# A change to a kernel

A Trainium2 kernel in raw Bass. Each change is traced through the code before it is run; then its result is given, and at the end why.

## The inputs

From the reference program:

~~~python
D_MODEL = 1024
BATCH = 1
SEQ = 256
DEPTH = 2
CHUNK = 64
HEAD_DIM = 64
ROT_DIM = HEAD_DIM // 4
ROPE_THETA = 500000.0
N_HEADS_A = 6
N_HEADS_B = 5
N_HEADS_C = 5
WIDTH_A = N_HEADS_A * HEAD_DIM
WIDTH_B = N_HEADS_B * HEAD_DIM
WIDTH_C = N_HEADS_C * HEAD_DIM
MIX_WIDTH = WIDTH_A + WIDTH_B + WIDTH_C
IDX_HEADS = 8
IDX_DIM = 64
TOPK_MAX = 256
PREV_CHUNKS = 8
BAND = (PREV_CHUNKS + 1) * CHUNK
REL_CLIP = 128
Q_BLOCK = 128
N_BRANCH = 3
FFN_HIDDEN = -(-8 * D_MODEL // (3 * 256)) * 256
RMS_EPS = 1e-6
FORGET_BIAS_LO = 2.0
FORGET_BIAS_HI = 6.0
SPLIT_SIZES = (WIDTH_A, WIDTH_A, WIDTH_A, IDX_HEADS * IDX_DIM, IDX_DIM, IDX_HEADS,
               3 * WIDTH_B, 3 * WIDTH_C, N_HEADS_C, N_BRANCH * D_MODEL)
IN_WIDTH = sum(SPLIT_SIZES)
N_MIXERS = 2
MOBA_HEADS = 16
MOBA_BLOCK = 256
MOBA_TOPK = 3
MOBA_Q_CHUNK = 32
DIL_GROUPS = ((128, 1), (512, 4), (2048, 16))
DIL_HEADS_PER_GROUP = 4
DIL_HEADS = DIL_HEADS_PER_GROUP * len(DIL_GROUPS)
DIL_BLOCK = 128
def setup_inputs(seed=0):
    out = dict(first_inputs(seed))
    for name, value in second_inputs(seed + 1).items():
        if name != "x":
            out[name + "_2"] = value
    return out
def setup_inputs(seed=0):
    import zlib
    import numpy as np
    out = dict(_drawn_inputs(seed))
    spreads = {}
    factors = {'ada_b': 3.32, 'norm1_g': 3.155}
    for name, (base, spread) in spreads.items():
        noise = np.random.default_rng([zlib.crc32(name.encode()), seed]).standard_normal(out[name].shape)
        drawn = base * np.exp(spread * noise) if base else spread * noise
        out[name] = __import__('jax').numpy.asarray(drawn.astype(out[name].dtype))
    for name, factor in factors.items():
        out[name] = (out[name] * factor).astype(out[name].dtype)
    return out
~~~

## The kernel

This version passes the check below. Parts that the changes do not touch are left out, as marked.

~~~python
from contextlib import ExitStack
import numpy as np
import concourse.bass as bass
from concourse import mybir
F32 = mybir.dt.float32
F32R = mybir.dt.float32r
I32 = mybir.dt.int32
ALU = mybir.AluOpType
ACT = mybir.ActivationFunctionType
AX_X = mybir.AxisListType.X
P = 128
S = 256
NT = S // P
D = 1024
KT = D // P
CW = 512
DEPTH = 2
DH = 64
# ... lines 19 to 75 left out
def constants():
# ... lines 77 to 93 left out
    at, cols = {}, 0
    for name, a in parts:
        at[name] = (cols, cols + a.shape[1])
# ... lines 97 to 100 left out
        self.sem, self.name, self.known, self.new = sem, name, book[0], book[1]
        self.count = 0
    def mark(self, event):
        self.count += 1
        self.new[self.name, event] = self.count
        return 1
    def at(self, event):
        return self.known[self.name, event] if self.known else 1
# ... lines 109 to 117 left out
            u["tiles"] = [[(k, (k - k0) // step)] for k in order]
# ... lines 119 to 122 left out
    def chunk(key, src, row0, ktiles, col0, ncols, steps=None):
# ... lines 124 to 128 left out
            u["tiles"] = [[(k0 + i, i)] for i in range(n)] if steps is None else steps[k0 // UNIT_K]
# ... lines 130 to 150 left out
        return dict(key=("ada", l, c), kind="ada", units=units, bank=FIRST_BANK.get((l, c), c % 2))
# ... lines 152 to 213 left out
        for cc, b in BRANCHES:
# ... lines 215 to 218 left out
        for cc in range(D // CW):
# ... lines 220 to 234 left out
        for cc in range(1 if l + 1 < DEPTH else 0, D // CW):
# ... lines 236 to 243 left out
        for cc in range(2):
# ... lines 245 to 249 left out
        for cc in range(2):
# ... lines 251 to 276 left out
def program(nc, ctx, dram, out, cat, book):
# ... lines 278 to 307 left out
    X, _ = place("x_rows", [P, NT, D])
    O, o_at = place("o_rows", [P, NT, D])
    HT, turned_at = place("turned", [P, KT, 2, S], F32R)
    SUM_LO, _ = place("sum_low", [P, 2, CW], F32R)
    ONES_R, _ = place("ones_rounded", [P, P], F32R)
    ONES = ONES_R[:, :].bitcast(F32)
    RAW, _ = place("raw_units", [P, NR, UNIT_K, CW])
    HI_, _ = place("hi_units", [P, NH, UNIT_K, CW], F32R)
    LO, _ = place("lo_units", [P, NH, UNIT_K, CW], F32R)
    VEC, _ = place("row_vectors", [P, NV, CW])
    PROJ, union = place("proj_rows", [P, NT, PROJ_W])
    GATES, gates_at = place("gate_rows", [P, NT, 3 * D])
    ADA_G, _ = place("ada_units", [P, NG, UNIT_K, CW], at=gates_at)
    ADA_P, _ = place("ada_units_3", [P, NPR, UNIT_K, CW], at=union)
    assert NPR * UNIT_K * CW <= NT * PROJ_W
    AT, _ = place("turned_wide", [P, DFF // P, 2, S], F32R, at=union)
    TG, _ = place("ffn_tanh", [P, 2, NT, CW], at=union + FFN // P * 2 * S * 4)
    RT, _ = place("mlp_relu", [P, 2, NT, CW], at=union + DFF // P * 2 * S * 4)
# ... lines 326 to 328 left out
    MOD, mod_at = place("mod_rows", [P, 6 * D], at=-(-one_end // 64) * 64)
    SUM_HI, _ = place("mod_rounded", [P, 6 * D], F32R, at=mod_at)
    ADA_U, _ = place("ada_units_4", [P, NU, UNIT_K, CW], at=mod_at + 6 * CW * 4)
    FIRST, _ = place("first_biases", [P, 4 * CW], at=turned_at + 4 * 2 * S * 4)
    free_at = [mod_at]
    def in_mod(name, shape):
        t, at = place(name, shape, at=free_at[0])
# ... lines 336 to 342 left out
    QKV, _ = place("qkv_rows", [P, NT, 3 * D], at=union)
    RTMP, _ = place("rotary_tmp", [P, 2, CW], at=union + DFF // P * 2 * S * 4)
# ... lines 345 to 348 left out
    SM, _ = place("scores", [P, 3, 3 * P])
# ... lines 350 to 352 left out
    WHOLE, _ = place("branch_turned", [P, 4, 2, S], F32R, at=o_at)
    MIXED, _ = place("mixed_turned", [P, 2, 2, S], F32R, at=mb_at)
    assert 4 * 2 * S * 4 <= NT * D * 4 and mb_at + 2 * 2 * S * 4 <= cm_at
    BT = [WHOLE[:, 0], WHOLE[:, 1], MIXED[:, 0], MIXED[:, 1], WHOLE[:, 2], WHOLE[:, 3]]
    ADA_M, _ = place("ada_units_2", [P, NC, UNIT_K, CW], at=pt_at)
    assert pt_at + NC * UNIT_K * CW * 4 <= cm_at + HC * 3 * P * 4
    n_early, n_const = cat["inv"][1], cat["dil0"][0]
    CON, _ = place("constants", [P, n_const])
    DILM, _ = place("dilated_masks", [P, 3, S], at=cm_at)
    SMALL, _ = place("small", [P, 420])
    SQ = SM[:, :, :].rearrange("p a b -> p (a b)")[:, 0:NT * CW].rearrange("p (t n) -> p t n", t=NT)
    POS, _ = place("positions_int", [P, NT], I32)
    RB, _ = place("rel_rows", [DEPTH * HB, 2 * REL + 1], at=cm_at)
    RE, _ = place("rel_extended", [DEPTH * HB, 3 * P], at=cm_at + 2048)
# ... lines 367 to 384 left out
    BANK = [ctx.enter_context(nc.psum_tensor(f"bank{i}", [P, CW], F32)) for i in range(8)]
    SB_ = (4, 5)
    TQ, TP = 6, 7
# ... lines 388 to 391 left out
    HALF = DIL_H // 2
# ... lines 393 to 406 left out
              "rows": [sem(f"ada_in_3_{i}") for i in range(NPR)], "upper": [sem(f"ada_in_4_{i}") for i in range(NU)],
# ... lines 408 to 421 left out
    drained = signal("drained")
# ... lines 423 to 425 left out
    rows = signal("rows")
    act_side = signal("act_side")
# ... lines 428 to 467 left out
    def freed_by(vec):
# ... lines 469 to 471 left out
        if what in ("norm1_g", "norm2_g"):
            return drained, ("ada", ix[0], ix[1] + (2 if what == "norm1_g" else 8))
        if what in ("ada_b", "b_in", "b_gate"):
            return drained, ({"ada_b": "ada", "b_in": "proj", "b_gate": "gate"}[what], *ix)
# ... lines 476 to 480 left out
    def _(sp):
        sp.dma_start(COND, dram["c"].rearrange("b (p k) -> (b p) k", p=P)).then_inc(c_in, 16)
        sp.dma_start(CON[:, 0:n_early], dram["constants"][:, 0:n_early]).then_inc(const_in, 16)
        for item in stream:
            if item["kind"] == "vec":
                n = item["index"]
                if n >= NV:
                    signal_, event = freed_by(vectors[n - NV])
                    sp.wait_ge(signal_.sem, signal_.at(event))
                (name, *ix), col0, ncols = item["src"]
                a = dram[name]
                row = (a[ix[0]:ix[0] + 1, :] if ix else a.rearrange("(a n) -> a n", a=1))[:, col0:col0 + ncols]
                sp.dma_start(VEC[:, n % NV, 0:ncols], row.to_broadcast([P, ncols])).then_inc(vec_in[n % NV], 16)
                continue
            old = item["evicts"]
            if old is not None and old["kind"] == "w":
                sp.wait_ge(lo_ready.sem, lo_ready.at((old["index"], old["n"] - 1)))
            elif old is not None:
                sp.wait_ge(ada_done_by(old).sem, ada_done_by(old).at(old["index"]))
# ... lines 500 to 506 stand in the diff
                    sp.dma_start(CON[:, n_early:n_const], dram["constants"][:, n_early:n_const]).then_inc(late_const_in, 16)
                if (l, c, i) == (0, 2, 2):
                    sp.dma_start(X[:, :, :], dram["x"][0].rearrange("(t p) d -> p t d", p=P)).then_inc(x_in, 16)
                src = dram["ada_w"][l].rearrange("(p k) n -> p k n", p=P)[:, i * UNIT_K:(i + 1) * UNIT_K, c * CW:(c + 1) * CW]
                sp.dma_start(ada_raw(item), src).then_inc(ada_in[item["home"]][item["slot"]], 16)
            else:
                if item["src"][0] == "tiles":
# ... lines 514 to 521 left out
                if key == dil_at:
                    sp.wait_ge(masked.sem, masked.at((DEPTH - 1, HI + HB + HC - 1)))
                    a0, b0 = cat["dil0"][0], cat["dil2"][1]
                    sp.dma_start(DILM[:, :, :], dram["constants"][:, a0:b0].rearrange("p (g k) -> p g k", g=3)).then_inc(dil_in, 16)
                sp.dma_start(RAW[:, item["slot"], 0:n, 0:ncols], a).then_inc(raw_in[item["slot"]], 16)
        for t in range(NT):
            if t == 0:
                sp.wait_ge(rows.sem, rows.at(("h", ("end2", 1), 0, 1)))
            else:
                sp.wait_ge(vec_used.sem, vec_used.at(("ln_mlp_b", 1, 1)))
            sp.dma_start(out[0, t * P:(t + 1) * P, :], X[:, t, :]).then_inc(out_in, 16)
        sp.wait_ge(out_in, 16 * NT)
    @block.gpsimd
    def _(pool):
        def gain_rows(half):
            pool.wait_ge(x_in, 16)
            g = vec_ready(pool, ("norm1_g", 0, half))
            cols = slice(half * CW, (half + 1) * CW)
# ... lines 540 to 544 left out
        def modulation_sum(u):
            pool.wait_ge(ada_in["mod"][0], 16 * (u["turn"] + 1))
            total = MOD[:, u["c"] * CW:(u["c"] + 1) * CW]
            for k in range(UNIT_K):
# ... lines 549 to 551 left out
                if kt:
                    ins.then_inc(pool_chain.sem, pool_chain.mark(("scaled", u["c"], kt)))
                    pool.wait_ge(pool_chain.sem, pool_chain.at(("scaled", u["c"], kt)))
# ... lines 555 to 561 left out
        def first_weights():
            n, n2 = HALF * NT, 2 * NT
# ... lines 564 to 569 left out
            pool.wait_ge(act_side.sem, act_side.at(("group_exp", 0)))
# ... lines 571 to 603 left out
    def _(pe):
        todo = [c for c in chunks]
        def pair_free(c):
            what, i, *half = c["before"]
            if half == [1] and what in ("wo", "mo") or c["before"] == ("ffo", 1, 1):
                pe.wait_ge(vec_used.sem, vec_used.at(("final_g", 1) if what == "ffo" else ({"wo": "ln_mix_b", "mo": "ln_mlp_b"}[what], i, 1)))
                return
            if what == "mit":
                pe.wait_ge(rows.sem, rows.at(("sum", i, half[0] + 1)))
# ... lines 613 to 618 stand in the diff
            else:
                pe.wait_ge(drained.sem, drained.at(c["before"]))
        def unit(c, i, A, tiles=range(NT), only=None, amid=None):
            u = c["units"][i]
            if i == 0 and tiles[0] == 0 and not only and c["before"] is not None:
                pair_free(c)
            s, w = u["index"] % NH, u["ncols"]
            nt = [(a, b) for tile in u["tiles"] for a, b in tile]
            pe.wait_ge(hi_ready.sem, hi_ready.at(u["index"]))
            for m, (a, b) in enumerate(nt):
                if only is not None and m != only:
# ... lines 630 to 643 left out
            elif i == len(c["units"]) - 1:
                ins.then_inc(product.sem, product.mark(("first tile", c["key"])))
        def tile_free(c, i):
            what, l, n = c["before"]
# ... lines 648 to 656 left out
            elif what == "fft":
                pe.wait_ge(drained.sem, drained.at(c["before"]))
# ... lines 659 to 677 left out
        def turned_product(key, between=None):
# ... lines 679 to 684 left out
        def ending(A, following=None):
# ... lines 686 to 726 left out
                    .then_inc(product.sem, product.mark(c["key"]))
                return
            pe.matmul(BANK[SB_[c["bank"]]][:, :], ONES[:, :], MOD[:, n * CW:(n + 1) * CW],
                      start=True, stop=True).then_inc(product.sem, product.mark(c["key"]))
# ... lines 731 to 770 left out
        def attention(tag, heads, src, weave, pipe, after=None):
# ... lines 772 to 810 left out
            for k in range(len(heads) + pipe["weigh"]):
                h = k - pipe["score"]
                if 0 <= h < len(heads) and h % 2 == 0:
# ... lines 814 to 817 left out
                    if h == 2 and heads[0]["kind"] != "I":
                        pe.wait_ge(drained.sem, drained.at(("qkv", tag[1], -(-3 * len(heads) * DH // CW) - 1)))
                    if h == 0 and heads[0]["kind"] == "I":
                        pe.wait_ge(drained.sem, drained.at(("ada", tag, (7, 9)[tag])))
# ... lines 822 to 830 left out
                if k < len(heads) and k % 2 == 0:
# ... lines 832 to 836 left out
                    if one["kind"] == "I" and one["h"] == 0:
                        pe.wait_ge(act_side.sem, act_side.at(("keys", tag)))
                    for what, at in (("q", 0), ("k", S))[:2 if with_k else 1]:
                        for t in range(NT):
                            cols = KEY2[:, t, :] if one[what] == two[what] else src[:, t, one[what]:one[what] + 2 * DH]
# ... lines 842 to 928 left out
            .then_inc(product.sem, product.mark(scale0["key"]))
        keep_running(1)
        for l in range(DEPTH):
# ... lines 932 to 973 left out
            def forget_products(l, c):
                if c == 0:
# ... lines 976 to 980 left out
                    pe.matmul(BANK[TP][:, HC:2 * HC], con("tri")[:, P:S], lf[:, 1, :], start=False, stop=True)\
                        .then_inc(forget.sem, forget.mark((l, "cols")))
                    return
                pe.wait_ge(rows.sem, rows.at(("forget cols", l) if c == 1 else ("forget mask", l, c - 2)))
# ... lines 985 to 994 left out
            ready = lambda g: (drained, ("branch", l, g // 2, "A"))
# ... lines 996 to 1009 left out
            first_turn = lambda l=l: turn_ffn(pe, turned, turned_lo, rows, drained, ("a", l), 0, CW // P, BANK, TQ, TP, O, con)
# ... lines 1011 to 1014 left out
        for i in range(2):
# ... lines 1016 to 1018 left out
            pe.wait_ge(drained.sem, drained.at(("qkv", i, -(-2 * len(heads) * DH // CW) - 1)))
# ... lines 1020 to 1028 left out
            first_turn = lambda i=i: turn_ffn(pe, turned, turned_lo, rows, drained, ("a2", i), 0, CW // P, BANK, TQ, TP, O, con)
# ... lines 1030 to 1053 left out
    def pair_banks(key):
        return [BANK[2 * by_key[key]["pair"] + t] for t in range(NT)]
    def tile_ready(e, key, t):
        if t == 0:
            e.wait_ge(product.sem, product.at(("first tile", key)))
# ... lines 1059 to 1062 left out
    def _(act):
# ... lines 1064 to 1075 left out
        def prep_chunk(key, ahead=NH):
            prep(last_unit[key] + 1 + ahead)
        def turn_hi(tag, A, ntiles=KT, order=None, part=slice(None)):
            for m, g in list(enumerate(order or range(-(-ntiles // 2))))[part]:
                n = min(2, ntiles - 2 * g)
                act.wait_ge(turned.sem, turned.at((tag, g)))
                act.activation(A[:, 2 * g:2 * g + n, 0, :], BANK[(TQ, TP)[m % 2]][:, 0:n * S].rearrange("p (k s) -> p k s", k=n),
                               ACT.Copy).then_inc(turned_hi.sem, turned_hi.mark((tag, g)))
        def first_hi(half):
            act.wait_ge(rows.sem, rows.at(("shift", half)))
            for g in (2 * half, 2 * half + 1):
                act.wait_ge(turned.sem, turned.at((("n1", 0), g)))
# ... lines 1088 to 1090 left out
                ins.then_inc(turned_hi.sem, turned_hi.mark((("n1", 0), g)))
        def turn_hi_ffn(tag, j, n):
            for t in range(NT):
                act.wait_ge(turned.sem, turned.at((tag, j, t)))
                act.activation(AT[:, 4 * j:4 * j + n, 0, t * P:(t + 1) * P], BANK[(TQ, TP)[t]][:, 0:n * P].rearrange("p (k s) -> p k s", k=n),
                               ACT.Copy).then_inc(turned_hi.sem, turned_hi.mark((tag, j, t)))
        def hidden_hi(tag, n, h):
            act.wait_ge(rows.sem, rows.at((tag, "hidden", n)))
            act.activation(AT[:, n, 0, :], h, ACT.Copy).then_inc(turned_hi.sem, turned_hi.mark((tag, "hidden", n)))
        def turn_hi_tile(tag, A, n):
            t, half = n // 2, n % 2
            act.wait_ge(turned.sem, turned.at((tag, "tile", n)))
            act.activation(A[:, 4 * half:4 * half + 4, 0, t * P:(t + 1) * P],
                           BANK[(TQ, TP)[n % 2]][:, :].rearrange("p (k s) -> p k s", k=4), ACT.Copy)\
                .then_inc(turned_hi.sem, turned_hi.mark((tag, "tile", n)))
        def squares(tag, half, event, tiles=range(NT), banks=None):
            signal_, name = event
            act.wait_ge(signal_.sem, signal_.at(name))
            if half:
                act.wait_ge(act_side.sem, act_side.at(("squares", tag, 0)))
            for t in tiles:
# ... lines 1112 to 1117 stand in the diff
            act.wait_ge(rows.sem, rows.at(("var", tag)))
            act.activation(dst, src, ACT.Sqrt, scale=scale, bias=con("eps")[:, eps:eps + 1])\
                .then_inc(act_side.sem, act_side.mark(("root", tag)))
        def across_norm(key, tag, rms, next_tag):
            m = min(SPLIT, len(by_key[key]["units"]))
            upto = last_unit[key] + 1 + NH - m
            prep(upto)
            if rms:
                act.wait_ge(act_side.sem, act_side.at(("squares", tag, 0)))
                for t in range(NT):
                    ins = act.activation(STAT[:, 4 + t:5 + t], STAT[:, t:t + 1], ACT.Identity, scale=1.0 / D, bias=con("eps")[:, 0:1])
                ins.then_inc(act_side.sem, act_side.mark(("half mean", tag)))
# ... lines 1130 to 1140 stand in the diff
                    prep(upto + min(m, 2 * t + half + 1))
                    if next_tag is not None:
                        turn_hi_tile(next_tag, HT, 2 * t + half)
        def pair_hi(l, h):
            p = (h - HI) // 2
            act.wait_ge(headed.sem, headed.at((l, h)))
            for part, lo, hi in pair_parts(p):
                ins = act.activation(part[lo:hi, 0, :], BANK[ONE["tp"][h - 1]][lo:hi, 0:S], ACT.Copy)
            ins.then_inc(turned_hi.sem, turned_hi.mark((("o", l), p)))
        def even_probs(tag, h):
            act.wait_ge(rows.sem, rows.at(("inverse sums", tag, h)))
            for m, cols in ((2 * h, slice(S, S + P)), (2 * h + 1, slice(0, S))):
                ins = act.activation(SM[:, h % N_SM, cols], SM[:, h % N_SM, cols], ACT.Copy, scale=RR[:, m:m + 1])
# ... lines 1154 to 1209 left out
        act.activation(CT, COND, ACT.Tanh, scale=0.5).then_inc(act_side.sem, act_side.mark("cond"))
# ... lines 1211 to 1216 left out
        for half in range(2):
            squares(("n1", 0), half, (act_side, "cond"))
        root(("n1", 0), RSTD, STAT[:, 0:NT], 0, 1.0 / D)
        for what, dst in (("sin", SIN), ("cos", COS)):
            act.wait_ge(rows.sem, rows.at(what))
            act.activation(dst, dst, ACT.Sin).then_inc(act_side.sem, act_side.mark(what))
# ... lines 1223 to 1225 left out
        for l in range(DEPTH):
# ... lines 1227 to 1233 left out
            for j in range(N_PROJ):
                prep_chunk(("proj", l, j))
                if j == 3:
# ... lines 1237 to 1240 left out
                    act.activation(KEY2.rearrange("p t (two d) -> p t two d", two=2),
                                   PROJ[:, :, KI:KI + DH].unsqueeze(2).to_broadcast([P, NT, 2, DH]), ACT.Copy)\
                        .then_inc(act_side.sem, act_side.mark(("keys", l)))
# ... lines 1244 to 1246 left out
            first = by_key[("gate", l, 0)]["units"][0]["index"]
            def gate_tanh(j, l=l):
                act.wait_ge(drained.sem, drained.at(("gate", l, j)))
                act.activation(GATES[:, :, j * CW:(j + 1) * CW], GATES[:, :, j * CW:(j + 1) * CW], ACT.Tanh, scale=0.5)\
                    .then_inc(act_side.sem, act_side.mark(("gate", l, j)))
            def weave(k, l=l):
                if k == 1:
                    act.wait_ge(rows.sem, rows.at(("nabs", l)))
                    act.activation(ZE, ZA, ACT.Exp).then_inc(act_side.sem, act_side.mark(("ze", l)))
                if k == 2:
                    act.wait_ge(rows.sem, rows.at(("zu", l)))
                    act.activation(ZL, ZU, ACT.Ln).then_inc(act_side.sem, act_side.mark(("zl", l)))
                if k == 4:
                    for h in range(HB):
                        act.wait_ge(bias_in[h], 16 * (l + 1))
                    act.activation(MB[0:CHUNK, :, 0:CHUNK], con("band")[0:CHUNK, S - CHUNK:S].unsqueeze(1).to_broadcast([CHUNK, HB, CHUNK]), ACT.Copy)\
                        .then_inc(act_side.sem, act_side.mark(("bias mask", l)))
                prep(first + k + 4)
# ... lines 1265 to 1267 left out
            for cc, b in BRANCHES[2:-1]:
                prep_chunk(("branch", l, cc, b), 3)
            turn_hi(("y", l), AT, part=slice(0, 1))
            prep_chunk(("branch", l, 1, "B"))
            turn_hi(("y", l), AT, part=slice(1, 2))
            prep_chunk(("branch", l, 1, "A"))
            turn_hi(("y", l), AT, part=slice(2, 3))
# ... lines 1275 to 1281 stand in the diff
            for t in range(NT):
                ins = act.activation(TG[:, 0, t, :], banks[t][:, :], ACT.Tanh, scale=0.5)
            ins.then_inc(act_side.sem, act_side.mark(("tg", l, 0)))
            prep_chunk(("ffu", l, 0))
            for n in range(CW // P, FFN // P):
                prep_chunk(("fft", l, n), NH - 1)
                if n == CW // P:
                    turn_hi_ffn(("a", l), 0, CW // P)
                gate, up = (tile_product(act, ("fft", l, n), 0), pair_banks(("fft", l, n))[1]) if l == 0 else (BANK[TQ], BANK[TP])
                if l:
                    act.wait_ge(rows.sem, rows.at(("gate tile", l, n)))
                act.activation(TGN[:, n % 2, 0, :], gate[:, 0:S], ACT.Tanh, scale=0.5)\
                    .then_inc(act_side.sem, act_side.mark(("tg", l, n)))
                prep_chunk(("fft", l, n))
# ... lines 1296 to 1302 stand in the diff
            for j in range(-(-3 * len(heads) * DH // CW)):
                prep_chunk(("qkv", i, j))
            def weave(k, i=i):
                if not i:
                    return
                if k in (HALF + TWO[1]["score"], DIL_H + TWO[1]["score"]):
                    s = k // DIL_H
                    act.wait_ge(rows.sem, rows.at(("group_max", s)))
                    part = MX[:, s * HALF * NT:(s + 1) * HALF * NT]
                    act.activation(part, part, ACT.Exp, scale=-1.0).then_inc(act_side.sem, act_side.mark(("group_exp", s)))
# ... lines 1313 to 1323 left out
            banks = product_ready(act, ("mi", i, 0))
            for t in range(NT):
                ins = act.activation(RT[:, 0, t, :], banks[t][:, :], ACT.Relu)
            ins.then_inc(act_side.sem, act_side.mark(("relu", i, 0)))
            for n in range(CW // P, DFF // P, 2):
# ... lines 1329 to 1331 left out
                for m in (n, n + 1):
                    act.wait_ge(rows.sem, rows.at(("sum", i, m)))
                    act.activation(RTN[:, m % 4, :], BANK[(TQ, TP)[m % 2]][:, 0:S], ACT.Relu).then_inc(act_side.sem, act_side.mark(("relu tile", i, m)))
# ... lines 1335 to 1339 left out
    def _(dve):
        v = nc.vector
        step = [0]
        def link(ins):
            step[0] += 1
            ins.then_inc(chain.sem, chain.mark(step[0]))
            dve.wait_ge(chain.sem, step[0])
        def tell(ins, signal_, event):
            ins.then_inc(signal_.sem, signal_.mark(event))
            dve.wait_ge(signal_.sem, signal_.at(event))
        def say(ins, event):
            tell(ins, rows, event)
# ... lines 1352 to 1365 left out
        def ada_upto(n):
            while ada_done[0] < len(ada_units) and ada_units[ada_done[0]][0] < n:
# ... lines 1368 to 1372 left out
                cols = slice(u["c"] * CW, (u["c"] + 1) * CW)
# ... lines 1374 to 1398 left out
        def ada_drain(key):
            _, l, c = key
            cols = slice(c * CW, (c + 1) * CW)
# ... lines 1402 to 1405 left out
            if name is None:
                tell(v.tensor_tensor(MOD[:, cols], bank[:, :], b, ALU.add), drained, key)
# ... lines 1408 to 1410 left out
            tell(v.scalar_tensor_tensor(MOD[:, cols], bank[:, :], 1.0, g, ALU.add, ALU.mult), drained, key)
        order = [c["key"] for c in chunks]
        def before(key):
# ... lines 1414 to 1423 left out
        def turn_lo(tag, A, ntiles=KT, order=None, part=slice(None)):
            for m, g in list(enumerate(order or range(-(-ntiles // 2))))[part]:
                n = min(2, ntiles - 2 * g)
                dve.wait_ge(turned_hi.sem, turned_hi.at((tag, g)))
                tell(v.tensor_tensor(A[:, 2 * g:2 * g + n, 1, :], BANK[(TQ, TP)[m % 2]][:, 0:n * S].rearrange("p (k s) -> p k s", k=n),
                                A[:, 2 * g:2 * g + n, 0, :].bitcast(F32), ALU.subtract),
                    turned_lo, (tag, g))
        def turn_lo_ffn(tag, j, n):
            for t in range(NT):
                dve.wait_ge(turned_hi.sem, turned_hi.at((tag, j, t)))
                tell(v.tensor_tensor(AT[:, 4 * j:4 * j + n, 1, t * P:(t + 1) * P], BANK[(TQ, TP)[t]][:, 0:n * P].rearrange("p (k s) -> p k s", k=n),
                                AT[:, 4 * j:4 * j + n, 0, t * P:(t + 1) * P].bitcast(F32), ALU.subtract),
                    turned_lo, (tag, j, t))
        def hidden_lo(tag, n, h):
            dve.wait_ge(turned_hi.sem, turned_hi.at((tag, "hidden", n)))
            tell(v.tensor_tensor(AT[:, n, 1, :], h, AT[:, n, 0, :].bitcast(F32), ALU.subtract), turned_lo, (tag, "tile", n))
        def both_parts(to, bank):
            return v.tensor_reduce(to, bank[:, :].rearrange("p (two s) -> p s two", two=2), AX_X, ALU.add)
        def turn_lo_tile(tag, A, n):
            t, half = n // 2, n % 2
            dve.wait_ge(turned_hi.sem, turned_hi.at((tag, "tile", n)))
# ... lines 1445 to 1455 stand in the diff
            say(v.tensor_tensor(STAT[:, 0:NT], STAT[:, 0:NT], STAT[:, 2:2 + NT], ALU.add), ("var", tag))
            dve.wait_ge(act_side.sem, act_side.at(("root", tag)))
            link(v.reciprocal(RR[:, 0:NT], RSTD))
        def first_rows(half):
            cols = slice(half * CW, (half + 1) * CW)
            scale = ("ada", 0, 2 + half)
            dve.wait_ge(gained.sem, gained.at(half))
            bank = product_ready(dve, scale)[0]
            for t in range(NT):
                ins = v.scalar_tensor_tensor(O[:, t, cols], bank[:, :], RR[:, t:t + 1], O[:, t, cols], ALU.mult, ALU.mult)
            say(ins, ("h", ("n1", 0), half))
            ada_drained.append(scale)
        def first_shift(half):
            shift = ("ada", 0, half)
            bank = product_ready(dve, shift)[0]
            say(v.tensor_copy(SHIFT[:, 4 * half:4 * half + 4], bank[:, 4 * half:4 * half + 4]), ("shift", half))
            ada_drained.append(shift)
        def first_lo(half):
            for g in (2 * half, 2 * half + 1):
                dve.wait_ge(turned_hi.sem, turned_hi.at((("n1", 0), g)))
# ... lines 1476 to 1479 left out
        def across_norm(take, norm, next_tag):
# ... lines 1481 to 1483 left out
            if next_tag is not None:
# ... lines 1485 to 1487 left out
            if next_tag is not None:
                turn_lo_tile(next_tag, HT, 1)
            norm(1)
            if next_tag is not None:
                turn_lo_tile(next_tag, HT, 2)
                turn_lo_tile(next_tag, HT, 3)
        def reciprocal_root(tag, t):
            dve.wait_ge(act_side.sem, act_side.at(("root", (tag, t))))
            link(v.reciprocal(RR[:, t:t + 1], RSTD[:, t:t + 1]))
        def across_rms(key, gain, factor, tag, coef, shift, next_tag):
            def take(t, step):
                if step == 0:
# ... lines 1500 to 1517 stand in the diff
                                                   MOD[:, shift + half * CW:shift + (half + 1) * CW], ALU.mult, ALU.add),
                            ("h", tag, t, half))
                        continue
                    g = vec_ready(dve, ("final_g", half))
                    ins = v.scalar_tensor_tensor(X[:, t, cols], bank[:, :], RR[:, t:t + 1], g, ALU.mult, ALU.mult)
                    if t:
                        vec_free(("final_g", half), ins)
                    else:
                        say(ins, ("h", tag, t, half))
            across_norm(take, norm, next_tag)
        def vec_free(name, ins):
            tell(ins, vec_used, name)
        def attention(tag, heads, mask_of, weave, pipe, outputs, late=None):
# ... lines 1531 to 1540 left out
            for k in range(len(heads) + pipe["weigh"]):
# ... lines 1542 to 1547 left out
                if 0 <= h < len(heads):
                    hd = heads[h]
                    if hd["kind"] == "I":
                        dve.wait_ge(act_side.sem, act_side.at(("keys", tag)))
# ... lines 1552 to 1591 left out
        dve.wait_ge(act_side.sem, act_side.at("cond"))
# ... lines 1593 to 1630 left out
        for l in range(DEPTH):
# ... lines 1632 to 1659 left out
            for j in range(N_PROJ):
# ... lines 1661 to 1664 left out
                banks = product_ready(dve, key)
# ... lines 1666 to 1668 left out
                tell(ins, drained, key)
                if j == 0:
                    if l == 0:
                        dve.wait_ge(act_side.sem, act_side.at("cos"))
# ... lines 1673 to 1683 left out
            def log_forget(step, l=l):
                if step == 0:
                    dve.wait_ge(act_side.sem, act_side.at(("ze", l)))
# ... lines 1687 to 1690 left out
                else:
                    dve.wait_ge(act_side.sem, act_side.at(("zl", l)))
# ... lines 1693 to 1700 left out
            first = by_key[("gate", l, 0)]["units"][0]["index"]
# ... lines 1702 to 1707 left out
            def weave(k, l=l):
# ... lines 1709 to 1712 left out
                if k == 3:
                    dve.wait_ge(forget.sem, forget.at((l, "cols")))
# ... lines 1715 to 1721 left out
                if k == HI:
                    dve.wait_ge(act_side.sem, act_side.at(("bias mask", l)))
            def late(k, pair_out, l=l):
# ... lines 1725 to 1728 left out
                if u > 0 and u % 4 == 0:
                    key = ("gate", l, u // 4 - 1)
                    b = vec_ready(dve, ("b_gate", l, u // 4 - 1))
                    banks = product_ready(dve, key)
                    j = u // 4 - 1
                    v.tensor_tensor(GATES[:, 0, j * CW:(j + 1) * CW], banks[0][:, :], b, ALU.add)
                    tell(v.tensor_tensor(GATES[:, 1, j * CW:(j + 1) * CW], banks[1][:, :], b, ALU.add), drained, key)
# ... lines 1736 to 1748 left out
            def branch_out(cc, b, l=l):
                n = "ABC".index(b)
                key = ("branch", l, cc, b)
                banks = product_ready(dve, key)
                j = (n * D + cc * CW) // CW
                dve.wait_ge(act_side.sem, act_side.at(("gate", l, j)))
                made = [GATES[:, t, 2 * D + cc * CW:2 * D + (cc + 1) * CW] for t in range(NT)]
                for t in range(NT):
                    g = GATES[:, t, j * CW:(j + 1) * CW]
                    ins = v.scalar_tensor_tensor(made[t] if b == "C" else banks[t][:, :], g, 1.0, banks[t][:, :], ALU.add, ALU.mult)
                if b == "C":
                    tell(ins, drained, key)
                    return
                link(ins)
                for t in range(NT):
                    ins = v.tensor_tensor(made[t], made[t], banks[t][:, :], ALU.add)
                tell(ins, drained, key)
            attention(l, heads_one(), mask_of, weave, ONE, pair_lo, late)
            branch_out(1, "C")
            branch_out(0, "B")
            branch_out(0, "A")
            branch_out(1, "B")
# ... lines 1771 to 1777 stand in the diff
                for t in range(NT):
# ... lines 1779 to 1791 stand in the diff
            banks = product_ready(dve, kg)
            dve.wait_ge(act_side.sem, act_side.at(("tg", l, 0)))
            for t in range(NT):
                ins = v.scalar_tensor_tensor(TG[:, 0, t, :], TG[:, 0, t, :], 1.0, banks[t][:, :], ALU.add, ALU.mult)
            tell(ins, drained, kg)
            after(kg)
            before(ku)
            banks = product_ready(dve, ku)
            for t in range(NT):
                ins = v.scalar_tensor_tensor(O[:, t, 0:CW], TG[:, 0, t, :], 0.5, banks[t][:, :], ALU.mult, ALU.mult)
            tell(ins, drained, ku)
            after(ku)
            for n in range(CW // P, FFN // P):
                key = ("fft", l, n)
                g, u = (bank[:, 0:S] for bank in (pair_banks(key) if l == 0 else (BANK[TQ], BANK[TP])))
# ... lines 1807 to 1809 left out
                if l:
                    say(both_parts(g, tile_product(dve, key, 0)), ("gate tile", l, n))
                if n > CW // P:
                    hidden_lo(("a", l), n - 1, pair_banks(("fft", l, n - 1))[1][:, 0:S] if l == 0 else u)
                if n < FFN // P - 1:
                    before(key)
                dve.wait_ge(act_side.sem, act_side.at(("tg", l, n)))
                link(v.scalar_tensor_tensor(tg, tg, 1.0, g, ALU.add, ALU.mult))
                if l:
                    tell(both_parts(u, tile_product(dve, key, 1)), drained, key)
                else:
                    tile_product(dve, key, 1)
                say(v.scalar_tensor_tensor(u, tg, 0.5, u, ALU.mult, ALU.mult), (("a", l), "hidden", n))
                after(key)
# ... lines 1824 to 1830 stand in the diff
        def residual(key):
            banks = product_ready(dve, key)
            for t in range(NT):
                ins = v.scalar_tensor_tensor(banks[t][:, :], X[:, t, 0:CW], ALPHA, banks[t][:, :], ALU.mult, ALU.add)
            link(ins)
            for t in range(NT):
                ins = v.bn_stats(stats[:, t, 0, :], banks[t][:, :])
            tell(ins, drained, key)
        def across_ln(key, tag, names, next_tag):
            g_name, b_name, i = names
            def take(t, step):
                if step == 0:
                    bank = tile_ready(dve, key, t)
                    link(v.scalar_tensor_tensor(bank[:, :], X[:, t, CW:2 * CW], ALPHA, bank[:, :], ALU.mult, ALU.add))
                else:
                    link(v.bn_stats(stats[:, t, 1, :], pair_banks(key)[t][:, :]))
            def norm(t):
                say(v.bn_aggr(MV[:, 2 * t:2 * t + 2], STAT[:, 12 * t:12 * t + 12]), ("var", (tag, t)))
                for half in range(2):
                    xs = X[:, t, half * CW:(half + 1) * CW]
# ... lines 1851 to 1866 left out
        for i in range(2):
# ... lines 1868 to 1870 left out
            for j in range(-(-w // CW)):
                key = ("qkv", i, j)
                n = min(CW, w - j * CW)
                banks = product_ready(dve, key)
# ... lines 1875 to 1890 left out
                tell(ins, drained, key)
# ... lines 1892 to 1895 left out
            else:
                dve.wait_ge(dil_in, 16)
                n2 = 2 * NT
                def raw_output(h, hd, bank):
                    dve.wait_ge(headed.sem, headed.at((("two", 1), h)))
                    to, made = O[:, :, hd["o"]:hd["o"] + DH], bank[:, 384:512].rearrange("p (t d) -> p t d", t=NT)
# ... lines 1902 to 1917 left out
                def group_weights():
                    dve.wait_ge(exped.sem, exped.at((("two", 1), DIL_H - 1)))
                    dve.wait_ge(act_side.sem, act_side.at(("group_exp", 1)))
# ... lines 1921 to 1961 left out
            dve.wait_ge(act_side.sem, act_side.at(("relu", i, 0)))
# ... lines 1963 to 1965 left out
            for n in range(CW // P, DFF // P, 2):
                key = ("mit", i, n)
                for m in (n, n + 1):
# ... lines 1969 to 1974 left out
                    dve.wait_ge(act_side.sem, act_side.at(("relu tile", i, m)))
# ... lines 1976 to 1979 left out
def turn_ffn(pe, turned, turned_lo, rows, drained, tag, j, n, BANK, TQ, TP, O, con):
    signal_, event = (drained, ("ffu", tag[1], j)) if tag[0] == "a" else (rows, (*tag, j))
# ... lines 1982 to 2004 left out
def in_tiles(inputs):
    out = {}
    for name, to in (("w_ffn_in", "w_ffn_tiles"), ("mlp_w_in_2", "mlp_w_tiles_2")):
        w = np.asarray(inputs[name])
        tiles = w.reshape(w.shape[0], KT, P, -1, P).transpose(0, 3, 2, 1, 4)
# ... lines 2010 to 2022 left out
~~~

## The check

Each version is built for the chip and then run in the instruction-level simulator with its race detector on. The run must end, and the outputs must be finite and agree with the reference within bounds. A version can fail by a data race, a semaphore race, a deadlock, NaN or inf, wrong values, a read of memory that it has not written, or a refusal by the build. The simulator fills memory that was never written with NaN and refuses most reads of bytes that still belong to an earlier tile. The race detector takes semaphore waits and drains, with what follows from them, as order. Queue order serves between TensorE's matmuls and transposes, except in the row-tile case below; on another engine it does not order a compute instruction's write after an earlier compute instruction's read, whatever the distance. It also counts as data races, when nothing orders them, two engines on one PSUM bank and 32-partition quadrant, reads included; two matmuls from different row tiles of one tiling mode into one bank and quadrant; and two Pool instructions in which different Q7 cores both read or both write the same 16 partitions, the cores being counted from each operand's start partition. A wait on an engine's compute instruction covers its earlier compute instructions. Most reads of SBUF or PSUM bytes last written under another tensor's name are refused, padding included.

## Change 1, to the kernel above

~~~diff
--- before.py
+++ after.py
@@ -500,7 +500,7 @@
             if item["kind"] == "ada":
                 l, c, i = item["l"], item["c"], item["i"]
                 if (l, c, i) == (1, 6, 0):
-                    sp.wait_ge(drained.sem, drained.at(("ffo", 0, 1)))
+                    sp.wait_ge(drained.sem, drained.at(("ffo", 0, 1, 1)))
                 if (l, c, i) in ((0, 10, 0), (1, 10, 0)):
                     sp.wait_ge(unit_used.sem, unit_used.at(last_unit["branch", l, 1, "B"]))
                 if (l, c, i) == (0, 4, 0):
@@ -613,6 +613,10 @@
                 return
             if what == "fft" and i == 0:
                 pe.wait_ge(turned_lo.sem, turned_lo.at((("a", 0), "tile", half[0])))
+                return
+            if what in ("wout", "ffo") and half == [1]:
+                pe.wait_ge(drained.sem, drained.at((*c["before"], 1)))
+                pe.wait_ge(act_side.sem, act_side.at(("kept", ("n2", i) if what == "wout" else ("n1", i + 1), 1, 1)))
                 return
             if c["before"][0] == "mi":
                 pe.wait_ge(rows.sem, rows.at(("a2", *c["before"][1:])))
@@ -1112,6 +1116,10 @@
                 ins = act.activation(SQ[:, t, :], banks[t][:, :] if banks else X[:, t, half * CW:(half + 1) * CW], ACT.Square,
                                      accum_out=STAT[:, 2 * half + t:2 * half + t + 1])
             ins.then_inc(act_side.sem, act_side.mark(("squares", tag, half) if len(tiles) == NT else ("squares", tag, half, *tiles)))
+        def keep_rows(tag, half, banks, tiles):
+            for t in tiles:
+                act.activation(X[:, t, half * CW:(half + 1) * CW], banks[t][:, :], ACT.Copy)\
+                    .then_inc(act_side.sem, act_side.mark(("kept", tag, half, t)))
         def bring_root_table(tag):
             act.activation(NMR[:, 0:1], con("eps")[:, 0:1], ACT.Sqrt).then_inc(act_chain.sem, act_chain.mark(("table", tag)))
         def root(tag, dst, src, eps, scale):
@@ -1130,11 +1138,14 @@
             bring_root_table(tag)
             for t in range(NT):
                 if rms:
-                    squares(tag, 1, (rows, ("x", key, t)), (t,), pair_banks(key) if tag == "final" else None)
+                    squares(tag, 1, (rows, ("x", key, t)), (t,), pair_banks(key))
                     act.wait_ge(act_side.sem, act_side.at(("half mean", tag)))
                     act.wait_ge(act_side.sem, act_side.at(("squares", tag, 1, t)))
                     act.activation(RSTD[:, t:t + 1], STAT[:, 2 + t:3 + t], ACT.Sqrt, scale=1.0 / D, bias=STAT[:, 4 + t:5 + t])\
                         .then_inc(act_side.sem, act_side.mark(("root", (tag, t))))
+                    if tag != "final":
+                        act.wait_ge(drained.sem, drained.at((*key, t)))
+                        keep_rows(tag, 1, pair_banks(key), (t,))
                 else:
                     root((tag, t), RSTD[:, t:t + 1], MV[:, 2 * t + 1:2 * t + 2], 1, 1.0)
                 for half in range(2):
@@ -1275,7 +1286,8 @@
             prep_chunk(("branch", l, 1, "A"), NH + 1)
             turn_hi(("y", l), AT, part=slice(3, 4))
             prep_chunk(("wout", l, 0))
-            squares(("n2", l), 0, (drained, ("wout", l, 0)))
+            squares(("n2", l), 0, (drained, ("wout", l, 0)), banks=pair_banks(("wout", l, 0)))
+            keep_rows(("n2", l), 0, pair_banks(("wout", l, 0)), range(NT))
             across_norm(("wout", l, 1), ("n2", l), True, ("n2", l))
             prep_chunk(("ffg", l, 0))
             banks = product_ready(act, ("ffg", l, 0))
@@ -1296,7 +1308,9 @@
                 hidden_hi(("a", l), n, up[:, 0:S])
             following = ("n1", l + 1) if l + 1 < DEPTH else "final"
             prep_chunk(("ffo", l, 0))
-            squares(following, 0, (drained, ("ffo", l, 0)), banks=pair_banks(("ffo", l, 0)) if l + 1 == DEPTH else None)
+            squares(following, 0, (drained, ("ffo", l, 0)), banks=pair_banks(("ffo", l, 0)))
+            if l + 1 < DEPTH:
+                keep_rows(following, 0, pair_banks(("ffo", l, 0)), range(NT))
             across_norm(("ffo", l, 1), following, True, following if l + 1 < DEPTH else ("x", 0))
         for i in range(2):
             heads = heads_two(i)
@@ -1445,11 +1459,6 @@
             part = A[:, 4 * half:4 * half + 4, :, t * P:(t + 1) * P]
             tell(v.tensor_tensor(part[:, :, 1, :], BANK[(TQ, TP)[n % 2]][:, :].rearrange("p (k s) -> p k s", k=4),
                                  part[:, :, 0, :].bitcast(F32), ALU.subtract), turned_lo, (tag, "tile", n))
-        def scaled(half, coef, tiles=range(NT), to=None):
-            for t in tiles:
-                cols = slice(half * CW, (half + 1) * CW)
-                ins = v.tensor_tensor(to[t][:, :] if to else O[:, t, cols], X[:, t, cols], MOD[:, coef + half * CW:coef + (half + 1) * CW], ALU.mult)
-            link(ins)
         def root_of_squares(tag):
             for half in range(2):
                 dve.wait_ge(act_side.sem, act_side.at(("squares", tag, half)))
@@ -1500,18 +1509,15 @@
                     bank = tile_ready(dve, key, t)
                     link(v.scalar_tensor_tensor(bank[:, :], bank[:, :], factor, MOD[:, gain + CW:gain + 2 * CW], ALU.mult, ALU.mult))
                     return
-                bank, xs = pair_banks(key)[t][:, :], X[:, t, CW:2 * CW]
-                say(v.tensor_tensor(bank if coef is None else xs, xs, bank, ALU.add), ("x", key, t))
+                bank = pair_banks(key)[t][:, :]
+                say(v.tensor_tensor(bank, X[:, t, CW:2 * CW], bank, ALU.add), ("x", key, t))
             def norm(t):
                 first, second = pair_banks((*key[:2], 0))[t], pair_banks(key)[t]
                 if coef is not None:
-                    ins = v.tensor_tensor(second[:, :], X[:, t, CW:2 * CW], MOD[:, coef + CW:coef + 2 * CW], ALU.mult)
-                    if t:
-                        tell(ins, drained, key)
-                    else:
-                        link(ins)
+                    ins = v.tensor_tensor(BANK[TP][:, :], second[:, :], MOD[:, coef + CW:coef + 2 * CW], ALU.mult)
+                    tell(ins, drained, (*key, t))
                 reciprocal_root(tag, t)
-                for half, bank in ((0, first), (1, second)):
+                for half, bank in ((0, first), (1, second if coef is None else BANK[TP])):
                     cols = slice(half * CW, (half + 1) * CW)
                     if coef is not None:
                         say(v.scalar_tensor_tensor(O[:, t, cols], bank[:, :], RR[:, t:t + 1],
@@ -1771,7 +1777,7 @@
             turn_lo(("y", l), AT, part=slice(0, 2))
             branch_out(1, "A")
             turn_lo(("y", l), AT, part=slice(2, 4))
-            def add_to_x(key, gain, factor, coef):
+            def add_to_x(key, gain, factor, tag, coef):
                 cc = key[-1]
                 before(key)
                 banks = product_ready(dve, key)
@@ -1779,13 +1785,15 @@
                     ins = v.scalar_tensor_tensor(banks[t][:, :], banks[t][:, :], factor, MOD[:, gain + cc * CW:gain + (cc + 1) * CW], ALU.mult, ALU.mult)
                 link(ins)
                 for t in range(NT):
-                    xs = X[:, t, cc * CW:(cc + 1) * CW]
-                    ins = v.tensor_tensor(banks[t][:, :] if coef is None else xs, xs, banks[t][:, :], ALU.add)
+                    ins = v.tensor_tensor(banks[t][:, :], X[:, t, cc * CW:(cc + 1) * CW], banks[t][:, :], ALU.add)
                 tell(ins, drained, key)
                 after(key)
                 if coef is not None:
-                    scaled(cc, coef, to=banks)
-            add_to_x(("wout", l, 0), 2 * D, 0.5, 4 * D)
+                    for t in range(NT):
+                        dve.wait_ge(act_side.sem, act_side.at(("kept", tag, cc, t)))
+                        ins = v.tensor_tensor(banks[t][:, :], banks[t][:, :], MOD[:, coef + cc * CW:coef + (cc + 1) * CW], ALU.mult)
+                    link(ins)
+            add_to_x(("wout", l, 0), 2 * D, 0.5, ("n2", l), 4 * D)
             across_rms(("wout", l, 1), 2 * D, 0.5, ("n2", l), 4 * D, 3 * D, ("n2", l))
             kg, ku = ("ffg", l, 0), ("ffu", l, 0)
             before(kg)
@@ -1824,7 +1832,7 @@
             hidden_lo(("a", l), FFN // P - 1, pair_banks(("fft", l, FFN // P - 1))[1][:, 0:S] if l == 0 else BANK[TP][:, 0:S])
             more = l + 1 < DEPTH
             following = ("n1", l + 1) if more else "final"
-            add_to_x(("ffo", l, 0), 5 * D, 1.0, D if more else None)
+            add_to_x(("ffo", l, 0), 5 * D, 1.0, following, D if more else None)
             across_rms(("ffo", l, 1), 5 * D, 1.0, following, D if more else None, 0,
                        following if more else ("x", 0))
         stats = STAT.rearrange("p (t c s) -> p t c s", t=NT, c=2)
~~~

### Trace

1. The hunks, in order.
- H1 (SP): the wait before ada unit (1,6,0) names `drained` event ("ffo",0,1,1) instead of ("ffo",0,1).
- H2 (PE `pair_free`): a chunk following ("wout"/"ffo", i, 1) waits `drained` (*before, 1) and `act_side` ("kept", tag, 1, 1).
- H3 (ACT): new `keep_rows` copies a PSUM bank into `X[:, t, half]` and marks ("kept", tag, half, t).
- H4 (ACT `across_norm`): second-half squares read `pair_banks(key)`; after the root, a wait on `drained` (*key, t), then `keep_rows`.
- H5, H6 (ACT): first-half squares read the banks of ("wout",l,0) and ("ffo",l,0), then `keep_rows` for half 0.
- H7 (DVE): `scaled` removed.
- H8 (DVE `across_rms`): the sum goes into the bank; the coefficient product goes into `BANK[TP]` (bank 7) and marks `drained` (*key, t); half 1 of `O` reads `BANK[TP]`.
- H9 to H11 (DVE `add_to_x`): the sum goes into the bank; an in-place multiply follows a wait on "kept"; `tag` is passed.

2. Names and legality. ("ffo",0,1,1) is marked in `norm(1)` because `coef = D` for l=0. It comes from the instruction that reads the same `MOD` columns as before, so H1 waits on the same point. In H2, ("ffo",1,1) returns earlier through `c["before"] == ("ffo", 1, 1)`. ("wout",i,1) asks for ("kept",("n2",i),1,1), and ("ffo",0,1) for ("kept",("n1",1),1,1); both are marked by H4. Each new DVE instruction has one PSUM input and one SBUF input, with fp32 output. The ACT copy is PSUM to SBUF fp32. No space is added. Whether `tile_free` or another hidden line still asks for the old `drained` event `key` is left out.

3. First-half banks, ("wout",0,0). DVE writes the sum into banks t=0,1 and does `tell(ins, drained, key)`. ACT `squares` waits on that event, reads both banks, then copies them, marking kept (0,0) and (0,1). DVE waits kept t before multiplying bank t. A wait on an ACT instruction covers its earlier ones, so both squares and copy t precede multiply t. Can multiply 0 overlap copy 1? Those are banks 2·pair and 2·pair+1, so they differ. ACT's write of `X[:, t, 0:CW]` follows DVE's read through the same `drained` wait. Closed by `dve.wait_ge(... ("kept", tag, cc, t))`.

4. Second-half bank, ACT against DVE. Trip t=0 runs as follows.
- DVE: `say(v.tensor_tensor(bank, X[:, t, CW:2 * CW], bank, ALU.add), ("x", key, t))` writes `second`.
- ACT: `squares(tag, 1, (rows, ("x", key, t)), (t,), pair_banks(key))` waits that event, then reads `second`.
- DVE in `norm(0)`: `v.tensor_tensor(BANK[TP][:, :], second[:, :], MOD[...], ALU.mult)` reads `second`. This stands before `reciprocal_root(tag, t)`, which is where DVE waits for ("root", (tag, t)).

Does anything order DVE's read of `second` with ACT's Square read of it? Before the change, Square read `X` in SBUF for non-final tags, so the bank belonged to DVE alone. For "final", `coef is None`, so after its sum DVE next touched the bank only after the root wait. Now both engines read the bank, all 128 partitions, released by the same event.

5. Waits that could close step 4. On ACT, the wait `drained.at((*key, t))` comes after Square and the root, so it orders only the copy. On DVE, between ("x", key, 0) and the multiply, the printed lines show only `say`'s wait on its own `rows` mark. The `take` function waits only through `tile_ready` (`product` for t = 0), `link` and `say`. A `turn_lo_tile(next_tag, HT, 0)` cannot come before `norm(0)`, because tile 0 is turned from the rows that `norm(0)` writes. Lines 1481–1483 and 1485–1487 are left out. The printed `take` and `norm` hold no `act_side` wait ahead of the multiply, and the diff adds none. The last `act_side` wait known on DVE is ("kept", tag, 0, 1), which ACT marks before `across_norm` starts and so before Square of half 1. The Trainium skill, "PSUM — Partial Sum Buffer", states that a ScalarE read and a VectorE read on one bank and quadrant collide. The check counts reads on a shared bank as a data race. For t=0 the pair is unordered, first at ("wout",0,1).

6. Trip t=1 of the same pair. DVE runs `turn_lo_tile(next_tag, HT, 1)` before `norm(1)`, waiting `turned_hi` (tag,"tile",1). ACT marks that in its t=0 trip, before `squares(..., (1,))` of t=1. The wait therefore covers ACT only up to tile 1, not the Square of t=1. DVE's multiply on `second` for t=1 and ACT's Square of that bank are unordered as well.

7. `BANK[TP]` as scratch, t=0. DVE writes bank 7, then reads it for half 1, marking ("h", tag, 0, 1). PE turns tile n into `BANK[(TQ, TP)[n % 2]]`, so tile 1 lands in bank 7 and needs rows (0, 1). The PE wait is left out; if it is on ("h", tag, 0, 1), PE's write follows DVE's read. Tile 0 uses bank 6. At ("wout", l, 1) the latest earlier users of bank 7 are the ("y", l) turns, whose `turn_lo` DVE told on `turned_lo` after waiting `turned_hi`. For l=1 at ffo the last use is `hidden_lo` on `BANK[TP]`, but `coef` is None there.

8. `BANK[TP]`, t=1. DVE's write follows `turn_lo_tile(..., 1)`, which waited ACT's read of bank 7 through `turned_hi` and told its own read on `turned_lo`. Tile 3 goes to bank 7 after ("h", tag, 1, 1). For `following = ("n1", 1)`, whether PE's ada or weave work touches bank 7 in that window lies in lines left out. No fault shows in the printed lines.

9. Copy of half 1. ACT waits (*key, t), marked by DVE's last read of `second`, since half 1 now reads bank 7. The copy has the bank alone, and its write of `X[:, t, CW:]` follows DVE's read through ("x", key, t). Deadlock? DVE marks (*key, t) before it waits on the root, and ACT marks the root before waiting on (*key, t), so no cycle forms. PE reuses the pair after both waits of H2; kept (1,1) covers ACT's earlier reads.

10. Later readers of `X`. The next `add_to_x` reads `X[:, t, 0:CW]`, covered by DVE's earlier kept (0, t) waits. `X[:, t, CW:]` is covered by later DVE waits on ACT, such as ("tg", l, 0) and `turned_hi` tiles, which ACT marks after the copy. The first banks are read by DVE for half 0 after `link(ins)`, and their reuse by PE is unchanged. Values agree: x_new × coef × RR + shift in both halves.

11. Weighing. Names, values and legality hold, and no wait cycle appears. The fault is in steps 4 to 6: ACT's Square and DVE's coefficient multiply both read `pair_banks(key)[t]` with no semaphore path between them. The race detector judges by order, so this should be reported on any schedule, first in `across_rms(("wout", 0, 1))`. A stale event name in hidden lines could refuse the build earlier, but nothing printed shows one. The forecast is a PSUM bank conflict, reported as a data race.

Verdict before the run: it fails with a data race (chance of passing: 7 in 100).

### Result

The version failed with a data race.

~~~text
PsumBankConflict: PSUM bank conflict (core 0): Activation READ(bank2) and the earlier DVE READ(bank2) both use PSUM bank 2, partitions 0-31, and nothing orders them: the earlier instruction is DVE instruction #379 and engine Activation is only synchronized with DVE instructions through #378.
Prior Instruction I-15780 : DVE TensorTensor wait:S[rows]>=38 out=[dt.float32@bank7_set:[[512, 128], [1, 512]]] in=[dt.float32@bank2_set:[[512, 128], [1, 512]], dt.float32@mod_rows_65_set+4608:[[6144, 128], [1, 512]]] op=AluOpType.mult  update:S[drained]++1
Current Instruction I-12851 : ACT Activation wait:S[act_side]>=17 out=[dt.float32@scores_76_set:[[1152, 128], [1, 512]], dt.float32@small_85_set+368:[[420, 128], [1, 1]]] in=[dt.float32@bank2_set:[[512, 128], [1, 512]], 0, 1, 0] func=ActivationFunctionType.Square  update:S[act_side]++1
~~~

## Trying a fix

Steps 4 to 6 found this fault. The message shows it for t=0: DVE #379 reads `bank2` as `second` and writes `bank7`, while ACT's Square reads `bank2`, synchronized with DVE only through #378. The multiply must wait for ("squares", tag, 1, t), in both trips.

~~~diff
--- before.py
+++ after.py
@@ -1515,4 +1515,5 @@
                 first, second = pair_banks((*key[:2], 0))[t], pair_banks(key)[t]
                 if coef is not None:
+                    dve.wait_ge(act_side.sem, act_side.at(("squares", tag, 1, t)))
                     ins = v.tensor_tensor(BANK[TP][:, :], second[:, :], MOD[:, coef + CW:coef + 2 * CW], ALU.mult)
                     tell(ins, drained, (*key, t))
~~~

ACT marks ("squares", tag, 1, t) on the Square itself, so the multiply follows that read. The Square needs only ("x", key, t), which DVE marks before `norm(t)`, and ACT asks for `drained` (*key, t) later, so no cycle forms. The copy already follows the multiply. The remaining risk is a fault hidden by the first: another user of bank 7 or of the freed pair in left-out TensorE lines. That risk looks moderate. Chance of passing: 77 in 100.

The patched version passed the check.

The run confirms that the wait removes the reported conflict and closes no cycle; the patched version was not run on a chip. It cures the fault, giving up only the overlap of multiply and Square. "must wait for" is too strong: `reciprocal_root(tag, t)` moved above the multiply would also order the pair. "needs only" is false: `if half:` adds a wait for ("squares", tag, 0), harmless here. The t=1 wait was not tested alone.

## Why change 1 failed

The rule comes from the message and from the Trainium skill, "PSUM — Partial Sum Buffer": two engines may not access one bank and quadrant unordered, reads included. The kernel before the change was safe because non-final Squares read `X`, and for "final" DVE waited for the root first. By that page, overlapping reads on a chip raise `PSUM_COLLISION` and mostly return wrong data (not run on a chip).

The trace in hindsight. Steps 4 and 5 hold and decide the case. Step 5 rested partly on left-out lines of DVE's `across_norm`; the message confirms that they hold no covering wait for t = 0. The t = 1 pair of step 6 was not reported, and the patched version orders it with the same wait. Steps 2, 7 and 8 left open stale event names in hidden lines, PE's wait before turning into bank 7, and other users of bank 7. The pass of the patched version settles these for the checker only.

To carry over. When a change moves a value from SBUF into a PSUM bank so that a second engine reads it there, list every access to that bank, reads included. Find what orders each cross-engine pair that shares a quadrant of it, since two readers released by the same event are not ordered with each other by that event.
